# A change to a kernel

A Trainium2 kernel in raw Bass. Each change is traced through the code before it is run; then its result is given, and at the end why.

## The inputs

From the reference program:

~~~python
D_MODEL = 2048
BATCH = 1
SEQ = 512
DEPTH = 2
N_MIXERS = 2
N_ATTN_LAYERS = (DEPTH + 1) // 2
N_LRU_LAYERS = DEPTH // 2
HEAD_DIM = 64
N_HEADS = D_MODEL // HEAD_DIM
N_KV_HEADS = N_HEADS // 8
GROUP = N_HEADS // N_KV_HEADS
WINDOW = 128
BLOCK = 128
Q_W = N_HEADS * HEAD_DIM
KV_W = N_KV_HEADS * HEAD_DIM
ATTN_IN_W = Q_W + 2 * KV_W + Q_W
LRU_W = D_MODEL
LRU_BLOCK_W = 256
N_LRU_BLOCKS = LRU_W // LRU_BLOCK_W
CONV_W = 4
C_RG = 8.0
LRU_IN_W = 2 * LRU_W
NORM_EPS = 1e-6
MASK_VALUE = -1e30
kernel_name = "hybrid_swa_sink_rglru_interleaved"
_drawn_inputs = setup_inputs
def setup_inputs(seed: int = 0) -> dict:
    key = jax.random.key(seed)
    ks = jax.random.split(key, 16)
    f32 = jnp.float32
    nrm = lambda k, shape, fan_in: jax.random.normal(k, shape, f32) * (fan_in ** -0.5)
    x = jax.random.normal(ks[0], (BATCH, SEQ, D_MODEL), f32)
    norm_pre = 1.0 + 0.05 * jax.random.normal(ks[1], (DEPTH, D_MODEL), f32)
    norm_post = 1.0 + 0.05 * jax.random.normal(ks[2], (DEPTH, D_MODEL), f32)
    attn_w_in = nrm(ks[3], (N_ATTN_LAYERS, D_MODEL, ATTN_IN_W), D_MODEL)
    attn_w_out = nrm(ks[4], (N_ATTN_LAYERS, Q_W, D_MODEL), Q_W)
    attn_sinks = 0.5 * jax.random.normal(ks[5], (N_ATTN_LAYERS, N_HEADS), f32)
    lru_w_in = nrm(ks[6], (N_LRU_LAYERS, D_MODEL, LRU_IN_W), D_MODEL)
    lru_conv_w = nrm(ks[7], (N_LRU_LAYERS, CONV_W, LRU_W), CONV_W)
    lru_conv_b = 0.01 * jax.random.normal(ks[8], (N_LRU_LAYERS, LRU_W), f32)
    lru_w_a = nrm(ks[9], (N_LRU_LAYERS, N_LRU_BLOCKS, LRU_BLOCK_W, LRU_BLOCK_W), LRU_BLOCK_W)
    lru_b_a = 0.01 * jax.random.normal(ks[10], (N_LRU_LAYERS, N_LRU_BLOCKS, LRU_BLOCK_W), f32)
    lru_w_x = nrm(ks[11], (N_LRU_LAYERS, N_LRU_BLOCKS, LRU_BLOCK_W, LRU_BLOCK_W), LRU_BLOCK_W)
    lru_b_x = 0.01 * jax.random.normal(ks[12], (N_LRU_LAYERS, N_LRU_BLOCKS, LRU_BLOCK_W), f32)
    u = jax.random.uniform(ks[13], (N_LRU_LAYERS, LRU_W), f32, 0.9, 0.999)
    a0 = u ** (1.0 / C_RG)
    lru_lambda = jnp.log(a0) - jnp.log1p(-a0)
    lru_w_out = nrm(ks[14], (N_LRU_LAYERS, LRU_W, D_MODEL), LRU_W)
    return {
        "x": x, "norm_pre": norm_pre, "norm_post": norm_post,
        "attn_w_in": attn_w_in, "attn_w_out": attn_w_out, "attn_sinks": attn_sinks,
        "lru_w_in": lru_w_in, "lru_conv_w": lru_conv_w, "lru_conv_b": lru_conv_b,
        "lru_w_a": lru_w_a, "lru_b_a": lru_b_a, "lru_w_x": lru_w_x, "lru_b_x": lru_b_x,
        "lru_lambda": lru_lambda, "lru_w_out": lru_w_out,
    }
def setup_inputs(seed=0):
    import zlib
    import numpy as np
    out = dict(_drawn_inputs(seed))
    spreads = {}
    factors = {'attn_sinks': 3.428, 'lru_b_a': 50.218, 'lru_b_x': 24.845}
    for name, (base, spread) in spreads.items():
        noise = np.random.default_rng([zlib.crc32(name.encode()), seed]).standard_normal(out[name].shape)
        drawn = base * np.exp(spread * noise) if base else spread * noise
        out[name] = __import__('jax').numpy.asarray(drawn.astype(out[name].dtype))
    for name, factor in factors.items():
        out[name] = (out[name] * factor).astype(out[name].dtype)
    return out
~~~

## The kernel

This version passes the check below. Parts that the changes do not touch are left out, as marked.

~~~python
from contextlib import ExitStack
import concourse.bass as bass
from concourse import mybir
F32 = mybir.dt.float32
F32R = mybir.dt.float32r
ALU = mybir.AluOpType
ACT = mybir.ActivationFunctionType
AX_X = mybir.AxisListType.X
ds = bass.ds
P = 128
SEQ = 512
D = 2048
KT = D // P
ST = SEQ // P
HEAD = 64
HEADS = D // HEAD
KV_HEADS = HEADS // 8
KV_W = KV_HEADS * HEAD
CHUNKS = D // 256
NB = SEQ // P
EPS = 1e-6
MASKED = -1e30
CONV = 4
LRU_BW = 256
DEPTH = 4
LRU_DEPTH = 3
U_V, U_K, U_Q = 0, 4, 8
U_ATT = 12
U_O1 = U_ATT + 8 * CHUNKS - 4
U_LRU = U_O1 + 40
U_O2 = U_LRU + 9 * CHUNKS
UNITS = U_O2 + 40
ATT_STEPS = {1: [("S", 0)], 3: [("S", 1)], 5: [("T", 0, 1)], 6: [("S", 2)], 7: [("V", 0), ("T", 1, 0)],
             8: [("T", 1, 1)], 9: [("S", 3)], 10: [("V", 1), ("T", 2, 0)], 11: [("T", 2, 1)],
             13: [("V", 2), ("T", 3, 0)], 14: [("T", 3, 1)], 15: [("V", 3)]}
TOGETHER = 5
EARLY = 3
ROOTS = ([("x", st) for st in range(4)]
         + [("A", 0), ("A", 1), ("B", 0), ("B", 1), ("A", 2), ("A", 3), ("B", 2), ("B", 3)]
         + [("C", st) for st in range(4)])
def t_index(c, b, k):
    return 7 * c + (0 if b == 0 else 2 * b - 1 + k)
def root_count(kind, st):
    return ROOTS.index((kind, st)) + 1
def depth(u):
    return DEPTH if u < U_LRU + 4 or u > U_O2 + 2 else LRU_DEPTH
def slot(u):
    return (u - U_LRU) % LRU_DEPTH if U_LRU + 4 <= u < U_O2 else u % DEPTH
def landed(u):
    n = 0
    for v in range(u + 1):
        if slot(v) == slot(u):
            n += 16
            if U_LRU <= v < U_O2 and (v - U_LRU) % 9 == 8:
                n += 16
    return n
def build(nc, x, norm_pre, norm_post, w_in, w_out, sinks, l_in, conv_w, conv_b, w_a, b_a, w_x, b_x,
          lam, l_out, out):
    ctx = ExitStack()
    with ctx:
        base = (nc.sbuf_base + 63) // 64 * 64
        cursor = [base]
        def place(name, shape, dt, at=None):
            size = 4
            for n in shape[1:]:
                size *= n
            if at is None:
                at = cursor[0]
                cursor[0] += (size + 31) // 32 * 32
            return nc.alloc_sbuf_tensor_at(name, shape, dt, offset=at)
        def sem(name):
            return ctx.enter_context(nc.semaphore(name))
# ... lines 73 to 87 left out
        stat = place("stat", [P, 128], F32)
# ... lines 89 to 98 left out
        K = 1024
# ... lines 100 to 108 left out
        y2 = place("y2", [P, ST, D], F32, y_at)
# ... lines 110 to 129 left out
        bank = [ctx.enter_context(nc.psum_tensor(f"bank{i}", [P, 512], F32)) for i in range(8)]
# ... lines 131 to 150 left out
        rstd_done = sem("rstd_done")
        scaled_done = sem("scaled_done")
        hg_done = sem("hg_done")
        h_ready = sem("h_ready")
# ... lines 155 to 188 left out
        mix_lo = sem("mix_lo")
        o_done = sem("o_done")
        o_copied = sem("o_copied")
        o_squared = sem("o_squared")
        xb_proj = sem("xb_proj")
        conv_begun = sem("conv_begun")
        conv_tap = sem("conv_tap")
        xc_hi_done = sem("xc_hi_done")
        xc_lo_done = sem("xc_lo_done")
        lgate_proj = sem("lgate_proj")
        lgate_tanh = sem("lgate_tanh")
        lgate_ready = sem("lgate_ready")
        ri_proj = sem("ri_proj")
        r_done = sem("r_done")
        i_done = sem("i_done")
        t_done = sem("t_done")
        root_t_done = sem("root_t_done")
        one_plus_t = sem("one_plus_t")
        q_recip = sem("q_recip")
        b_step = sem("b_step")
        a_done = sem("a_done")
        ix_done = sem("ix_done")
        scan_done = sem("scan_done")
        lmix_ready = sem("lmix_ready")
        stored = sem("stored")
        LAM, B_A, B_X, CONV_B, CONV_W = 0, 16, 32, 48, 64
        def w_unit(w, row0, kts, col0, cols):
            return w[ds(row0, kts * P), ds(col0, cols)].rearrange("(k p) n -> p k n", p=P)
        def bcast(ap, shape):
            return ap.to_broadcast(shape)
        block = ctx.enter_context(nc.Block())
        @block.sync
        def _(sp):
            def load(s, u, free_after, src, parts=1):
                if free_after is not None:
                    sp.wait_ge(lo_done, free_after)
                dst = raw[:, s, :].rearrange("p (k n) -> p k n", n=src[0].shape[2])
                at = 0
                for part in src:
                    k = part.shape[1]
                    sp.dma_start(dst[:, at:at + k, :], part).then_inc(raw_landed[s], 16)
                    at += k
            def free(u):
                return u - depth(u) + 1 if u >= depth(u) else None
            def load_x(st):
                sp.dma_start(h[:, st, :], x[st * P:(st + 1) * P, :]).then_inc(x_landed[st], 16)
            def load_kv(u0, j, col0):
                load(slot(u0 + j), u0 + j, free(u0 + j), [w_unit(w_in, j * 512, 4, col0, 256)])
            sp.dma_start(gain_row[:], norm_pre[0:1, :]).then_inc(row_landed, 16)
            load_x(0)
            load_kv(U_V, 0, D + KV_W)
# ... lines 240 to 244 left out
            load_x(3)
            sp.dma_start(nsink[:], sinks.to_broadcast([P, HEADS])).then_inc(small_landed, 16)
            rows = [(lam, LAM, 1), (b_a, B_A, 1), (b_x, B_X, 1), (conv_b, CONV_B, 1), (conv_w, CONV_W, CONV)]
            for v, r0, n in rows:
                sp.dma_start(vec_rows[r0:r0 + n * KT, :], v).then_inc(small_landed, 16)
            for j in range(4):
                load_kv(U_K, j, D)
            for j in range(4):
                load_kv(U_Q, j, 0)
            def att_units(i, last):
                g0 = D + 2 * KV_W
                for p in range(4 if last else 8):
                    u = U_ATT + 8 * i + p
                    src = w_unit(w_in, (p % 4) * 512, 4, g0 + 256 * i if p < 4 else 256 * i + 256, 256)
                    load(p % DEPTH, u, u - DEPTH + 1, [src])
            with sp.Fori(0, CHUNKS - 1) as i:
                att_units(i, False)
            att_units(CHUNKS - 1, True)
            def out_units(w, u0):
                def chunk(n, u0n, frees):
                    for p in range(8):
                        if isinstance(n, int) and n == 0 and p == 3 and u0 == U_O2:
                            sp.wait_ge(lmix_ready, CHUNKS - 1)
                        load(p % DEPTH, u0n + p, frees(p), [w_unit(w, p * 256, 2, 512 * n, 512)])
                chunk(0, u0, lambda p: free(u0 + p))
                with sp.Fori(1, 3) as n:
                    chunk(n, u0 + 8 * n, lambda p: u0 + 8 * n + p - DEPTH + 1)
                for half in range(2):
                    chunk(3, u0 + 24 + 8 * half, lambda p: free(u0 + 24 + 8 * half + p))
            out_units(w_out, U_O1)
            def lru_units(j, last):
                for p in range(5 if last else 9):
                    u = U_LRU + 4 + 9 * j + p
                    if p < 4:
                        src = [w_unit(l_in, p * 512, 4, D + 256 * j, 256)]
                    elif p == 4:
                        src = [w_unit(w_a, LRU_BW * j, 2, 0, 256), w_unit(w_x, LRU_BW * j, 2, 0, 256)]
                    else:
                        src = [w_unit(l_in, (p - 5) * 512, 4, 256 * j + 256, 256)]
                    load((4 + p) % LRU_DEPTH, u, u - LRU_DEPTH + 1, src)
            for j in range(4):
                load(slot(U_LRU + j), U_LRU + j, free(U_LRU + j), [w_unit(l_in, j * 512, 4, 0, 256)])
            with sp.Fori(0, CHUNKS - 1) as j:
                lru_units(j, False)
            lru_units(CHUNKS - 1, True)
            out_units(l_out, U_O2)
            for st in range(ST):
                for half in range(2):
                    sp.wait_ge(h_ready, 4 * (ST + st) + 2 * half + 2)
                    cols = slice(half * D // 2, (half + 1) * D // 2)
                    sp.dma_start(out[st * P:(st + 1) * P, cols], h[:, st, cols]).then_inc(stored, 16)
            sp.wait_ge(stored, 32 * ST)
        @block.gpsimd
        def _(pool):
            nc.gpsimd.memset(ones_row[:], 1.0).then_inc(consts_ready, 1)
            nc.gpsimd.memset(ident[:], 0.0).then_inc(consts_ready, 1)
            nc.gpsimd.memset(mask[:], 0.0).then_inc(consts_ready, 1)
            nc.gpsimd.memset(eps[:], EPS).then_inc(consts_ready, 1)
            pool.wait_ge(consts_ready, 4)
            nc.gpsimd.affine_select(out=ident[:], in_=ident[:], compare_op=ALU.not_equal, fill=1.0, base=0,
                                    pattern=[[-1, P]], channel_multiplier=1).then_inc(consts_ready, 1)
            nc.gpsimd.affine_select(out=mask[:], in_=mask[:], compare_op=ALU.is_ge, fill=MASKED, base=-1,
                                    pattern=[[1, 2 * P]], channel_multiplier=-1).then_inc(consts_ready, 1)
            pool.wait_ge(consts_ready, 6)
            nc.gpsimd.affine_select(out=mask[:], in_=mask[:], compare_op=ALU.is_ge, fill=MASKED, base=P,
                                    pattern=[[-1, 2 * P]], channel_multiplier=1).then_inc(consts_ready, 1)
            nc.gpsimd.memset(stat[:, 127:128], 0.0).then_inc(mix_ready, 1)
            nc.gpsimd.memset(stat[:, 125:126], 0.0).then_inc(ix_done, 1)
            def gate_mix(c):
                pool.wait_ge(pv_read, 4 * c + 4)
                pool.wait_ge(gate_ready, c + 2)
                nc.gpsimd.tensor_tensor(mix[:, ds(2 * c, 2), :], mix[:, ds(2 * c, 2), :], gate[:], ALU.mult)\
                    .then_inc(mix_ready, 1)
            with pool.Fori(0, CHUNKS - 1) as c:
                gate_mix(c)
            gate_mix(CHUNKS - 1)
            pool.wait_ge(mix_ready, CHUNKS + 1)
            pool.dma_start(gain_post[:], norm_post[0:1, :].to_broadcast([P, D])).then_inc(post_landed, 16)
            for st in range(2):
                pool.dma_start(x_again[st][:], x[st * P:(st + 1) * P, :]).then_inc(again_landed[st], 16)
            pool.wait_ge(mix_lo, CHUNKS)
            pool.dma_start(gain_pre[:], norm_pre[1:2, :].to_broadcast([P, D])).then_inc(pre2_landed, 16)
            pool.wait_ge(pre2_landed, 16)
            for st in range(ST):
                if st >= 2:
                    pool.wait_ge(u_turned, 4 * (ST + st - 1))
                for j in range(4):
                    cols = slice(512 * j, 512 * j + 512)
                    pool.wait_ge(h_ready, 4 * st + j + 1)
                    nc.gpsimd.tensor_tensor(un[:, st % 2, cols], h[:, st, cols], gain_pre[:, cols], ALU.mult)\
                        .then_inc(hg_done, 1)
                if st < 2:
                    pool.dma_start(x_again[st][:], x[(st + 2) * P:(st + 3) * P, :]).then_inc(again_landed[st], 16)
            def lru_product(j):
                pool.wait_ge(i_done, j + 1)
                nc.gpsimd.tensor_tensor(ig[:], ig[:], xc[:], ALU.mult).then_inc(ix_done, 1)
            with pool.Fori(0, CHUNKS - 1) as j:
                lru_product(j)
            lru_product(CHUNKS - 1)
            pool.wait_ge(lmix_ready, CHUNKS)
            pool.dma_start(gain_post[:], norm_post[1:2, :].to_broadcast([P, D])).then_inc(post_landed, 16)
        @block.scalar
        def _(act):
            def split_hi(s, u, landed_at, used):
                act.wait_ge(raw_landed[s], landed_at)
                if used is not None:
                    act.wait_ge(weights_used, used)
                nc.scalar.activation(w_hi[:, s, :], raw[:, s, :], ACT.Copy).then_inc(hi_done, 1)
            def split(u):
                split_hi(slot(u), u, landed(u), u - depth(u) + 1 if u >= depth(u) else None)
            def norm_turned(m, groups=range(4)):
                st = m % ST
                for j in groups:
                    g = 4 * m + j
                    act.wait_ge(u_turned, g + 1)
                    nc.scalar.activation(u_hi[:, 4 * j:4 * j + 4, st * P:(st + 1) * P],
                                         bank[4 + j][:].rearrange("p (k s) -> p k s", k=4), ACT.Copy)\
                        .then_inc(u_hi_done, 1)
            def norm_root(st):
                act.wait_ge(x_landed[st], 16)
                nc.scalar.activation(square[:], h[:, st, :], ACT.Square, accum_out=stat[:, 2 * st:2 * st + 1])\
                    .then_inc(sq_done, 1)
                act.wait_ge(sq_done, st + 1)
                nc.scalar.activation(stat[:, 2 * st + 1:2 * st + 2], stat[:, 2 * st:2 * st + 1], ACT.Sqrt,
                                     bias=eps[:, 0:1], scale=1.0 / D).then_inc(root_done, 1)
            act.wait_ge(consts_ready, 4)
            nc.scalar.activation(stat[:, 124:125], eps[:, 0:1], ACT.Sqrt)
            norm_root(0)
            split(U_V)
            norm_turned(0, range(2))
            split(U_V + 1)
            norm_turned(0, range(2, 4))
            norm_root(1)
            split(U_V + 2)
            split(U_V + 3)
            norm_turned(1)
            norm_root(2)
            norm_turned(2)
            norm_root(3)
            norm_turned(3)
            for j in range(7):
                split(U_K + j)
            act.wait_ge(weights_used, U_K + 4)
            for t in range(2):
                for half in range(2):
                    nc.scalar.activation(kc[64 * half:64 * half + 64, 2 * t + 1, :],
                                         bank[4 + t][64:128, :], ACT.Copy).then_inc(k_kept, 1)
            def kg_build(c, group):
                act.wait_ge(k_kept, 8)
                nc.scalar.activation(kg_hi[:], kc[:, group, :], ACT.Copy).then_inc(kg_hi_done, 1)
            def v_build(c, group):
                act.wait_ge(v_kept, 4)
                nc.scalar.activation(v_both[:, :, 0:HEAD], vc[:, :, ds(group * HEAD, HEAD)], ACT.Copy)\
                    .then_inc(v_hi_done, 1)
            def q_kept(c):
                for t in range(2):
                    if t == 0:
                        act.wait_ge(q_proj, c + 1)
                    else:
                        act.wait_ge(weights_used, U_Q + 4 + 8 * c)
                    for odd in range(2):
                        rows = slice(HEAD * odd, HEAD * odd + HEAD)
                        nc.scalar.activation(q_both[rows, 2 * t + odd, :], bank[t][rows, :], ACT.Copy,
                                             scale=HEAD ** -0.5).then_inc(q_hi_done, 1)
            kg_build(0, 0)
            v_build(0, 0)
# ... lines 411 to 416 left out
            def exps(c, b):
                e = 4 * c + b
                w = P if b == 0 else 2 * P
                act.wait_ge(shift_done, e + 1)
                for hd in range(4):
                    nc.scalar.activation(probs[:, b % 2, hd, 0:w], probs[:, b % 2, hd, 0:w], ACT.Exp,
                                         bias=shift[:, b % 2, hd:hd + 1],
                                         accum_out=row_sum[:, b % 2, hd:hd + 1]).then_inc(exp_done, 1)
                act.wait_ge(sink_shift_done, e + 1)
                nc.scalar.activation(sink_exp[:, b % 2, :], sink_shift[:, b % 2, :], ACT.Exp).then_inc(exp_done, 1)
            def att_slot(c, s):
                for step in ATT_STEPS.get(s, ()):
                    if step[0] == "T":
                        _, b, k = step
                        act.wait_ge(p_turned, t_index(c, b, k) + 1)
                        if b:
                            act.wait_ge(pv_done, 4 * c + b)
                        nc.scalar.activation(pt_hi[:, k, :], bank[6][:], ACT.Copy).then_inc(pt_hi_done, 1)
                    elif step[0] == "V":
                        act.wait_ge(pv_done, 4 * c + step[1] + 1)
                        nc.scalar.activation(pv_low[:], bank[7][HEAD:P, :], ACT.Copy).then_inc(pv_low_kept, 1)
                for step in ATT_STEPS.get(s - 1, ()):
                    if step[0] == "S":
                        exps(c, step[1])
            def mix_split(layer, w):
                act.wait_ge(lmix_ready if layer else mix_ready, w + (1 if layer else 2))
                act.wait_ge(weights_used, (U_O2 - 1 if layer else U_O1) - 3 + w // 2)
                nc.scalar.activation(u_hi[:, 2 * w:2 * w + 2, :], mix[:, 2 * w:2 * w + 2, :], ACT.Copy)\
                    .then_inc(mix_hi, 1)
            def keep_gate(c):
                act.wait_ge(mix_ready, c + 1)
                for t in range(2):
                    if t == 0:
                        act.wait_ge(gate_proj, c + 1)
                    else:
                        act.wait_ge(weights_used, U_ATT + 4 + 8 * c)
                    nc.scalar.activation(gate[:, t, :], bank[2 + t][:], ACT.Tanh, scale=0.5).then_inc(gate_tanh, 1)
            def att_body(c, last):
                for s in range(8 if last else 16):
# ... lines 456 to 478 left out
            def squares(layer, st, n):
                u0 = U_O2 if layer else U_O1
                if isinstance(n, int) and n == 3:
                    if st % 2:
                        act.wait_ge(weights_used, u0 + 24 + 8 * (st // 2) + 8)
                    else:
                        act.wait_ge(o_done, 11 * layer + 10 + st // 2)
                elif st == ST - 1:
                    act.wait_ge(weights_used, u0 + 8 * n + 8)
                else:
                    act.wait_ge(o_done, 11 * layer + 3 * n + st + 1)
                nc.scalar.activation(dump[:], bank[st][:], ACT.Square,
                                     accum_out=stat[:, ds(8 + 4 * st + n, 1)]).then_inc(o_squared, 1)
                act.wait_ge(o_squared, 16 * layer + 4 * n + st + 1)
            def root(kind, st):
                n = root_count(kind, st)
                act.wait_ge(sum_done, n - ST)
                nc.scalar.activation(stat[:, 80 + n:81 + n], stat[:, 60 + n:61 + n], ACT.Sqrt,
                                     bias=eps[:, 0:1], scale=1.0 / D).then_inc(root_done, 1)
            def residual_squares(st):
                for j in range(4):
                    act.wait_ge(h_ready, 4 * st + j + 1)
                    nc.scalar.activation(dump[:], h[:, st, 512 * j:512 * j + 512], ACT.Square,
                                         accum_out=stat[:, 100 + 4 * st + j:101 + 4 * st + j]).then_inc(sq_done, 1)
                    act.wait_ge(sq_done, ST + 4 * st + j + 1)
            def out_phase(layer, u0, extra):
                kind = "C" if layer else "A"
                for p in range(EARLY * layer, 8):
                    extra(p)
                    if p < 6:
                        mix_split(layer, p + 2)
                    split(u0 + p + 3)
                with act.Fori(1, 3) as n:
                    for p in range(8):
                        if p == 0:
                            for st in range(ST):
                                squares(layer, st, n - 1)
                        u = u0 + 8 * n + p + 3
                        s = (u0 + p + 3) % DEPTH
                        split_hi(s, u, 32 * n + landed(u0 + 8 + p + 3) - 32, u - DEPTH + 1)
                for p in range(8):
                    if p == 0:
                        for st in range(ST):
                            squares(layer, st, 2)
                    split(u0 + 24 + p + 3)
                first = u0 + 32
                squares(layer, 0, 3)
                squares(layer, 1, 3)
                split(first + 3)
                root(kind, 0)
                root(kind, 1)
                split(first + 4)
                if layer == 0:
                    residual_squares(0)
                    root("B", 0)
                split(first + 5)
                split(first + 6)
                split(first + 7)
                if layer == 0:
                    residual_squares(1)
                    root("B", 1)
                    split(U_LRU)
                squares(layer, 2, 3)
                root(kind, 2)
                if layer == 1:
                    squares(layer, 3, 3)
                    root(kind, 3)
                    return
                norm_turned(ST)
                norm_turned(ST + 1)
                split(U_LRU + 1)
                squares(layer, 3, 3)
                split(U_LRU + 2)
                root(kind, 3)
                residual_squares(2)
                root("B", 2)
                split(U_LRU + 3)
                residual_squares(3)
                root("B", 3)
                norm_turned(ST + 2)
                norm_turned(ST + 3)
            def att_tail(p):
                for s in (8 + 2 * p, 9 + 2 * p):
                    att_slot(CHUNKS - 1, s)
            out_phase(0, U_O1, att_tail)
            for p in range(1, 3):
                split(U_LRU + p + 3)
            def lru_body(j, last):
                def next_split(p):
                    if last:
                        split(U_LRU + 4 + 9 * j + p + 2)
                        return
                    u = U_LRU + 4 + 9 * j + p + 2
                    s = (4 + p + 2) % LRU_DEPTH
                    k0 = landed(U_LRU + 4 + p + 2)
                    per = landed(U_LRU + 13 + p + 2) - k0
                    split_hi(s, u, k0 + per * j, u - LRU_DEPTH + 1)
                def column(v, t):
                    return vec[:, ds(v + 2 * j + t, 1)]
                act.wait_ge(vec_ready, 1)
                act.wait_ge(ix_done, j + 1)
                for t in range(2):
                    if t == 0:
                        act.wait_ge(xb_proj, j + 1)
                    else:
                        act.wait_ge(weights_used, U_LRU + 4 + 9 * j)
                    nc.scalar.activation(xc[:, t, :], bank[t][:], ACT.Identity, bias=column(CONV_B, t),
                                         scale=column(CONV_W + 3 * KT, t)).then_inc(conv_begun, 1)
                next_split(0)
                act.wait_ge(conv_tap, 6 * j + 6)
                nc.scalar.activation(xc_hi[:], xc[:], ACT.Copy).then_inc(xc_hi_done, 1)
                for p in (1, 2, 3):
                    next_split(p)
                silu = lgate_last if last else lgate
                for t in range(2):
                    if t == 0 and not last:
                        act.wait_ge(lgate_proj, j + 1)
                    else:
                        act.wait_ge(weights_used, U_LRU + 8 + 9 * j)
                    nc.scalar.activation(silu[:, t, :], bank[2 + t][:], ACT.Tanh, scale=0.5)\
                        .then_inc(lgate_tanh, 1)
                next_split(4)
# ... lines 601 to 607 left out
                for t in range(2):
                    if t == 0:
                        act.wait_ge(ri_proj, 3 * j + 3)
                    else:
                        act.wait_ge(weights_used, U_LRU + 9 + 9 * j)
                    ins = nc.scalar.activation(ig[:, t, :], bank[6 + t][:], ACT.Sigmoid, bias=column(B_X, t))
                ins.then_inc(i_done, 1)
# ... lines 615 to 623 left out
                act.wait_ge(t_done, 2 * j + 2)
                nc.scalar.activation(bt[:], rg[:], ACT.Sqrt, scale=4.0).then_inc(root_t_done, 1)
                if last:
                    for p in range(3, EARLY + 2):
# ... lines 628 to 638 left out
        def _(dve):
            def split_lo(s, u):
                dve.wait_ge(hi_done, u + 1)
                nc.vector.tensor_tensor(w_lo[:, s, :], raw[:, s, :], w_hi[:, s, :].bitcast(F32), ALU.subtract)\
                    .then_inc(lo_done, 1)
            def split(u):
                split_lo(slot(u), u)
            def norm_turned(m, groups=range(4)):
                st = m % ST
                for j in groups:
                    g = 4 * m + j
                    at = u_lo[:, 4 * j:4 * j + 4, st * P:(st + 1) * P]
                    dve.wait_ge(u_hi_done, g + 1)
                    nc.vector.tensor_tensor(at, bank[4 + j][:].rearrange("p (k s) -> p k s", k=4),
                                            u_hi[:, 4 * j:4 * j + 4, st * P:(st + 1) * P].bitcast(F32),
                                            ALU.subtract).then_inc(u_lo_done, 1)
            def reciprocal_root(kind, st, column):
                n = root_count(kind, st)
                rstd = stat[:, 40 + n:41 + n]
                dve.wait_ge(root_done, n)
                nc.vector.reciprocal(rstd, stat[:, column:column + 1]).then_inc(rstd_done, 1)
                dve.wait_ge(rstd_done, n)
                return rstd
            def norm_x(st):
# ... lines 663 to 676 left out
            def keep_gain(j):
                dve.wait_ge(gain_spread, j + 1)
                nc.vector.tensor_copy(gain_pre[:, 512 * j:512 * j + 512], bank[j][:]).then_inc(gain_kept, 1)
            nc.vector.memset(stat[:, 126:127], 0.0).then_inc(gate_ready, 1)
            norm_x(0)
            split(U_V)
# ... lines 683 to 690 left out
            def keep_values(b):
                if b < NB - 1:
                    dve.wait_ge(v_proj, b + 1)
                else:
                    dve.wait_ge(weights_used, U_V + 4)
                nc.vector.tensor_scalar(vc[:, b, :], bank[b][:, 0:KV_W], 0.5, None, ALU.mult).then_inc(v_kept, 1)
            norm_turned(2)
            norm_x(3)
# ... lines 699 to 714 left out
                def step(ins):
                    n[0] += 1
                    ins.then_inc(soft_step, 1)
                    dve.wait_ge(soft_step, n[0])
# ... lines 719 to 732 left out
            def kg_build(c, group):
                dve.wait_ge(kg_hi_done, c + 1)
                nc.vector.tensor_tensor(kg_lo[:], kc[:, group, :], kg_hi[:].bitcast(F32), ALU.subtract)\
                    .then_inc(kg_lo_done, 1)
            def v_build(c, group):
                dve.wait_ge(v_hi_done, c + 1)
                nc.vector.tensor_tensor(v_both[:, :, HEAD:P], vc[:, :, ds(group * HEAD, HEAD)],
                                        v_both[:, :, 0:HEAD].bitcast(F32), ALU.subtract).then_inc(v_lo_done, 1)
            def q_kept(c):
                for hd in range(4):
                    high = slice(HEAD * (hd % 2), HEAD * (hd % 2) + HEAD)
                    low = slice(HEAD - HEAD * (hd % 2), 2 * HEAD - HEAD * (hd % 2))
                    dve.wait_ge(q_hi_done, 4 * c + hd + 1)
                    nc.vector.scalar_tensor_tensor(out=q_both[low, hd, :], in0=bank[hd // 2][high, :],
                                                   scalar=HEAD ** -0.5, in1=q_both[high, hd, :].bitcast(F32),
                                                   op0=ALU.mult, op1=ALU.subtract).then_inc(q_lo_done, 1)
            kg_build(0, 0)
            v_build(0, 0)
# ... lines 751 to 754 left out
            nc.vector.scalar_tensor_tensor(out=soft[:, 0, :], in0=lamv, scalar=-1.0, in1=lamv,
                                           op0=ALU.mult, op1=ALU.min).then_inc(soft_step, 1)
            nc.vector.tensor_scalar(nsink[:], nsink[:], -1.0, None, ALU.mult).then_inc(soft_step, 1)
            split(U_Q + 4)
            softplus()
# ... lines 760 to 796 left out
            def att_slot(c, s):
                for step in ATT_STEPS.get(s, ()):
# ... lines 799 to 803 left out
                    elif step[0] == "V":
                        b = step[1]
                        dve.wait_ge(pv_low_kept, 4 * c + b + 1)
                        for half in range(2):
                            high, low = (at.rearrange("p (t e q) -> p t e q", t=2, e=2)[:, :, half, :]
                                         for at in (bank[7][0:HEAD, :], pv_low[:]))
                            rows = slice(HEAD * half, HEAD * half + HEAD)
                            ins = nc.vector.tensor_tensor(mix[rows, ds(2 * c, 2), b * P:(b + 1) * P], high, low,
                                                          ALU.add)
                        ins.then_inc(pv_read, 1)
                for step in ATT_STEPS.get(s - 2, ()):
# ... lines 815 to 819 left out
            def mix_split(layer, w):
                dve.wait_ge(mix_hi, CHUNKS * layer + w + 1)
                nc.vector.tensor_tensor(u_lo[:, 2 * w:2 * w + 2, :], mix[:, 2 * w:2 * w + 2, :],
                                        u_hi[:, 2 * w:2 * w + 2, :].bitcast(F32), ALU.subtract).then_inc(mix_lo, 1)
            def keep_gate(c):
                for t in range(2):
                    dve.wait_ge(gate_tanh, 2 * c + t + 1)
                    ins = nc.vector.scalar_tensor_tensor(out=gate[:, t, :], in0=gate[:, t, :], scalar=1.0,
                                                         in1=bank[2 + t][:], op0=ALU.add, op1=ALU.mult)
                ins.then_inc(gate_ready, 1)
            def att_body(c, last):
# ... lines 831 to 841 left out
                    if s == 8:
                        keep_gate(c)
                if not last:
                    kg_build(c + 1, (c + 1) // 2)
                    q_kept(c + 1)
                    v_build(c + 1, (c + 1) // 2)
            with dve.Fori(0, CHUNKS - 1) as c:
                att_body(c, False)
            att_body(CHUNKS - 1, True)
            def copies(layer, st, n):
                y = h if layer == 0 else y2
                dve.wait_ge(o_squared, 16 * layer + 4 * n + st + 1)
                nc.vector.tensor_tensor(y[:, st, ds(512 * n, 512)], bank[st][:], gain_post[:, ds(512 * n, 512)],
                                        ALU.mult).then_inc(o_copied, 1)
            def total(kind, st, first):
                n = root_count(kind, st)
                nc.vector.tensor_reduce(stat[:, 60 + n:61 + n], stat[:, first:first + 4], AX_X, ALU.add)\
                    .then_inc(sum_done, 1)
            def output_total(layer, st):
                dve.wait_ge(o_squared, 16 * layer + 12 + st + 1)
                total("C" if layer else "A", st, 8 + 4 * st)
            def output_root(layer, st):
                kind = "C" if layer else "A"
                return reciprocal_root(kind, st, 80 + root_count(kind, st))
            def residual(layer, st, rstd):
                dve.wait_ge(o_copied, 16 * layer + 13 + st)
                if layer == 0:
                    dve.wait_ge(again_landed[st % 2], 16 * (st // 2 + 1))
                for j in range(4):
                    cols = slice(512 * j, 512 * j + 512)
                    y, other = (y2[:, st, cols], h[:, st, cols]) if layer else (h[:, st, cols], x_again[st % 2][:, cols])
                    nc.vector.scalar_tensor_tensor(out=h[:, st, cols], in0=y, scalar=rstd, in1=other,
                                                   op0=ALU.mult, op1=ALU.add).then_inc(h_ready, 1)
            def input_total(st):
                dve.wait_ge(sq_done, ST + 4 * st + 4)
                total("B", st, 100 + 4 * st)
            def next_norm(st):
                rstd = reciprocal_root("B", st, 80 + root_count("B", st))
                for j in range(4):
                    at = un[:, st % 2, 512 * j:512 * j + 512]
                    dve.wait_ge(hg_done, 4 * st + j + 1)
                    nc.vector.tensor_scalar(at, at, rstd, None, ALU.mult).then_inc(un_ready, 1)
            def out_phase(layer, u0, extra):
                for p in range(EARLY * layer, 8):
                    extra(p)
                    if p < 6:
                        mix_split(layer, p + 2)
                    split(u0 + p + 3)
                dve.wait_ge(post_landed, 16 * (layer + 1))
                with dve.Fori(1, 3) as n:
                    for p in range(8):
                        if p == 0:
                            for st in range(ST):
                                copies(layer, st, n - 1)
                        split_lo((u0 + p + 3) % DEPTH, u0 + 8 * n + p + 3)
                for p in range(8):
                    if p == 0:
                        for st in range(ST):
                            copies(layer, st, 2)
                    split(u0 + 24 + p + 3)
                first = u0 + 32
                copies(layer, 0, 3)
                copies(layer, 1, 3)
                split(first + 3)
                output_total(layer, 0)
                output_total(layer, 1)
                rstds = [output_root(layer, st) for st in range(2)]
                split(first + 4)
                residual(layer, 0, rstds[0])
                if layer == 0:
                    input_total(0)
                split(first + 5)
                residual(layer, 1, rstds[1])
                split(first + 6)
                split(first + 7)
                if layer == 0:
                    next_norm(0)
                    input_total(1)
                    split(U_LRU)
                    next_norm(1)
                copies(layer, 2, 3)
                output_total(layer, 2)
                rstd = output_root(layer, 2)
                if layer == 1:
                    residual(layer, 2, rstd)
                    copies(layer, 3, 3)
                    output_total(layer, 3)
                    residual(layer, 3, output_root(layer, 3))
                    return
                norm_turned(ST)
                residual(layer, 2, rstd)
                norm_turned(ST + 1)
                split(U_LRU + 1)
                copies(layer, 3, 3)
                output_total(layer, 3)
                split(U_LRU + 2)
                residual(layer, 3, output_root(layer, 3))
                input_total(2)
                split(U_LRU + 3)
                next_norm(2)
                input_total(3)
                next_norm(3)
                norm_turned(ST + 2)
                norm_turned(ST + 3)
            def att_tail(p):
                for s in (8 + 2 * p, 9 + 2 * p):
                    att_slot(CHUNKS - 1, s)
            out_phase(0, U_O1, att_tail)
            for p in range(1, 3):
                split(U_LRU + p + 3)
            def lru_body(j, last):
                def next_split(p):
                    split_lo((4 + p + 2) % LRU_DEPTH if not last else slot(U_LRU + 4 + 9 * j + p + 2),
                             U_LRU + 4 + 9 * j + p + 2)
                dve.wait_ge(conv_begun, 2 * j + 2)
                for back in (1, 2, 3):
                    if back > 1:
                        dve.wait_ge(conv_tap, 6 * j + 2 * back - 2)
                    for t in range(2):
                        nc.vector.scalar_tensor_tensor(
                            out=xc[:, t, back:SEQ], in0=bank[t][:, 0:SEQ - back],
                            scalar=vec[:, ds(CONV_W + (3 - back) * KT + 2 * j + t, 1)], in1=xc[:, t, back:SEQ],
                            op0=ALU.mult, op1=ALU.add).then_inc(conv_tap, 1)
                next_split(0)
                dve.wait_ge(xc_hi_done, j + 1)
# ... lines 967 to 970 left out
                for t in range(2):
                    dve.wait_ge(lgate_tanh, 2 * j + t + 1)
                    nc.vector.scalar_tensor_tensor(out=silu[:, t, :], in0=silu[:, t, :], scalar=1.0,
                                                   in1=bank[2 + t][:], op0=ALU.add, op1=ALU.mult)\
                        .then_inc(lgate_ready, 1)
                next_split(4)
# ... lines 977 to 979 left out
                dve.wait_ge(t_done, 2 * j + 2)
                nc.vector.tensor_scalar(decay[:], rg[:], 1.0, None, ALU.add).then_inc(one_plus_t, 1)
                if last:
                    split(U_O2 + 2)
# ... lines 984 to 995 left out
                dve.wait_ge(root_t_done, j + 1)
                nc.vector.tensor_tensor(bt[:], bt[:], decay[:], ALU.mult).then_inc(b_step, 1)
                dve.wait_ge(b_step, 2 * j + 1)
                nc.vector.tensor_scalar(decay[:], decay[:], 2.0, -1.0, ALU.mult, ALU.add).then_inc(a_done, 1)
                if last:
                    split(U_O2 + EARLY + 2)
                else:
                    next_split(7)
                dve.wait_ge(ix_done, j + 2)
                nc.vector.tensor_tensor(bt[:], bt[:], ig[:], ALU.mult).then_inc(b_step, 1)
                dve.wait_ge(a_done, j + 1)
                dve.wait_ge(b_step, 2 * j + 2)
# ... lines 1008 to 1014 left out
                nc.vector.scalar_tensor_tensor(out=mix[:, ds(2 * j, 2), :], in0=rg[:], scalar=0.5, in1=silu[:],
                                               op0=ALU.mult, op1=ALU.mult).then_inc(lmix_ready, 1)
            with dve.Fori(0, CHUNKS - 1) as j:
                lru_body(j, False)
# ... lines 1019 to 1021 left out
        def _(pe):
            def weights(s):
                return (w_hi[:, s, :].rearrange("p (k n) -> p k n", n=256),
                        w_lo[:, s, :].rearrange("p (k n) -> p k n", n=256))
            def three(out_ap, lhs_hi, lhs_lo, rhs_hi, rhs_lo, start, stop, shared=False):
                pe.matmul(out_ap, lhs_hi, rhs_hi, start=start, stop=False, skip_group_check=shared)
                pe.matmul(out_ap, lhs_hi, rhs_lo, start=False, stop=False, skip_group_check=shared)
                return pe.matmul(out_ap, lhs_lo, rhs_hi, start=False, stop=stop, skip_group_check=shared)
            def project_half(s, part, tile, half):
                hi, lo = weights(s)
                tokens = slice(256 * half, 256 * half + 256)
                for kk in range(4):
                    kt = 4 * part + kk
                    cols = slice(tile * P, (tile + 1) * P)
                    ins = three(bank[tile][:, tokens], hi[:, kk, cols], lo[:, kk, cols], u_hi[:, kt, tokens],
                                u_lo[:, kt, tokens], kt == 0 and half == 0, kt == KT - 1 and half == 1,
                                shared=True)
                return ins
            def project(s, part, banks, tile):
                hi, lo = weights(s)
                for kk in range(4):
                    kt = 4 * part + kk
                    cols = slice(tile * P, (tile + 1) * P)
                    ins = three(bank[banks + tile][:], hi[:, kk, cols], lo[:, kk, cols], u_hi[:, kt, :],
                                u_lo[:, kt, :], kt == 0, kt == KT - 1)
                return ins
            def turn(m, groups=range(4)):
                for j in groups:
                    g = 4 * m + j
                    pe.wait_ge(un_ready, g + 1)
                    if g >= 4:
                        pe.wait_ge(u_lo_done, g - 3)
                    for k in range(4):
                        ins = pe.transpose(bank[4 + j][:, k * P:(k + 1) * P],
                                           un[:, m % 2, (4 * j + k) * P:(4 * j + k + 1) * P], ident[:])
                    ins.then_inc(u_turned, 1)
# ... lines 1058 to 1110 left out
            def turn_probs(c, b, k):
                if b == 0 or k == 0:
                    pe.wait_ge(probs_ready, 4 * c + b + 1)
                if b:
                    pe.wait_ge(pt_lo_done, t_index(c, b, k))
                at = 0 if b == 0 else k * P
                for hd in range(4):
                    ins = pe.transpose(bank[6][:, hd * P:(hd + 1) * P], probs[:, b % 2, hd, at:at + P], ident[:])
                ins.then_inc(p_turned, 1)
            def weigh_values(c, b):
                if b == 0:
                    pe.wait_ge(v_lo_done, c + 1)
                    pe.wait_ge(mix_ready, c + 1)
                else:
                    pe.wait_ge(pv_read, 4 * c + b)
                pe.wait_ge(pt_lo_done, t_index(c, b, 1) + 1)
                for k in ((1,) if b == 0 else (0, 1)):
                    kb = b - 1 + k
                    pe.matmul(bank[7][:], v_both[:, kb, :], pt_hi[:, k, :], start=b == 0 or k == 0, stop=False)
                    ins = pe.matmul(bank[7][:], v_both[:, kb, :], pt_lo[:, k, :], start=False, stop=k == 1)
                ins.then_inc(pv_done, 1)
            def att_slot(c, s):
                for step in ATT_STEPS.get(s, ()):
                    if step[0] == "S":
                        scores(c, step[1])
                    elif step[0] == "T":
                        turn_probs(c, step[1], step[2])
                    else:
                        weigh_values(c, step[1])
# ... lines 1140 to 1171 left out
            def out_phase(layer, u0):
# ... lines 1173 to 1176 left out
                    def attention(st, p=p):
                        if layer == 0 and p == 0 and st == 1:
                            pe.wait_ge(gate_ready, CHUNKS + 1)
                        if layer == 0 and st % 2 and p < 4:
                            att_slot(CHUNKS - 1, 8 + 2 * p + st // 2)
                    out_unit((u0 + p) % DEPTH, p, range(ST), attention)
                with pe.Fori(1, 3) as n:
                    for p in range(8):
                        pe.wait_ge(lo_done, u0 + 8 * n + p + 1)
                        if p == 0:
                            pe.wait_ge(o_copied, b0 + 4 * n - 3)
                        def copied(st, p=p):
                            if p == 0 and st < ST - 1:
                                pe.wait_ge(o_copied, b0 + 4 * n - 3 + st + 1)
                        out_unit((u0 + p) % DEPTH, p, range(ST), copied)
                for half in range(2):
                    for p in range(8 if half == 0 else TOGETHER):
                        pe.wait_ge(lo_done, u0 + 24 + 8 * half + p + 1)
                        if p == 0:
                            pe.wait_ge(o_copied, b0 + 10 + 2 * half)
                        out_unit((u0 + p) % DEPTH, p, range(2 * half, 2 * half + 2), lambda st: None)
                for p in range(TOGETHER, 8):
# ... lines 1199 to 1208 left out
            for j in range(4):
                pe.wait_ge(u_lo_done, 4 * (ST + 1) + j + 1)
                pe.wait_ge(lo_done, U_LRU + j + 1)
                for tile in range(2):
                    project_half(slot(U_LRU + j), j, tile, 0)
# ... lines 1214 to 1223 left out
            def lru_body(j, last):
                for p in range(5 if last else 9):
                    s = (4 + p) % LRU_DEPTH
                    pe.wait_ge(lo_done, U_LRU + 4 + 9 * j + p + 1)
                    if p == 4:
                        pe.wait_ge(xc_lo_done, j + 1)
# ... lines 1230 to 1257 left out
def program(nc, a, out):
    rows = lambda ap, spec, **k: ap.rearrange(spec, **k)
    build(
        nc,
        rows(a["x"], "b s d -> (b s) d"), a["norm_pre"], a["norm_post"],
        rows(a["attn_w_in"], "a k n -> (a k) n"), rows(a["attn_w_out"], "a k n -> (a k) n"), a["attn_sinks"],
        rows(a["lru_w_in"], "a k n -> (a k) n"),
        rows(a["lru_conv_w"], "a c (t p) -> (a c t) p", p=P), rows(a["lru_conv_b"], "a (t p) -> (a t) p", p=P),
        rows(a["lru_w_a"], "a g i o -> (a g i) o"), rows(a["lru_b_a"], "a g (t p) -> (a g t) p", p=P),
        rows(a["lru_w_x"], "a g i o -> (a g i) o"), rows(a["lru_b_x"], "a g (t p) -> (a g t) p", p=P),
        rows(a["lru_lambda"], "a (t p) -> (a t) p", p=P),
        rows(a["lru_w_out"], "a k n -> (a k) n"),
        rows(out, "b s d -> (b s) d"),
    )
INPUTS = ["x", "norm_pre", "norm_post", "attn_w_in", "attn_w_out", "attn_sinks", "lru_w_in", "lru_conv_w",
          "lru_conv_b", "lru_w_a", "lru_b_a", "lru_w_x", "lru_b_x", "lru_lambda", "lru_w_out"]
def kernel(**inputs):
# ... lines 1275 to 1279 left out
    for name in INPUTS:
        a = np.ascontiguousarray(inputs[name])
        arrays[f"in_{name}"] = a
        args[name] = nc.dram_tensor(f"in_{name}", a.shape, mybir.dt.from_np(a.dtype), kind="ExternalInput").ap()
    out = nc.dram_tensor("out", (1, SEQ, D), F32, kind="ExternalOutput").ap()
# ... lines 1285 to 1287 left out
~~~

## The check

Each version is built for the chip and then run in the instruction-level simulator with its race detector on. The run must end, and the outputs must be finite and agree with the reference within bounds. A version can fail by a data race, a semaphore race, a deadlock, NaN or inf, wrong values, a read of memory that it has not written, or a refusal by the build. The simulator fills memory that was never written with NaN and refuses most reads of bytes that still belong to an earlier tile.

## Change 1, to the kernel above

~~~diff
--- before.py
+++ after.py
@@ -210,6 +210,8 @@
         ix_done = sem("ix_done")
         scan_done = sem("scan_done")
         lmix_ready = sem("lmix_ready")
+        last_part_scaled = sem("last_part_scaled")
+        last_part_ready = sem("last_part_ready")
         stored = sem("stored")
         LAM, B_A, B_X, CONV_B, CONV_W = 0, 16, 32, 48, 64
         def w_unit(w, row0, kts, col0, cols):
@@ -288,12 +290,20 @@
                 lru_units(j, False)
             lru_units(CHUNKS - 1, True)
             out_units(l_out, U_O2)
-            for st in range(ST):
+            def store(st, col0, cols):
+                at = slice(col0, col0 + cols)
+                sp.dma_start(out[st * P:(st + 1) * P, at], h[:, st, at]).then_inc(stored, 16)
+            for st in range(ST - 1):
                 for half in range(2):
                     sp.wait_ge(h_ready, 4 * (ST + st) + 2 * half + 2)
-                    cols = slice(half * D // 2, (half + 1) * D // 2)
-                    sp.dma_start(out[st * P:(st + 1) * P, cols], h[:, st, cols]).then_inc(stored, 16)
-            sp.wait_ge(stored, 32 * ST)
+                    store(st, half * D // 2, D // 2)
+            for j in (0, 1, 3, 2):
+                if j == 3:
+                    sp.wait_ge(last_part_ready, 1)
+                else:
+                    sp.wait_ge(h_ready, 4 * (2 * ST - 1) + j + 1)
+                store(ST - 1, 512 * j, 512)
+            sp.wait_ge(stored, 16 * (2 * (ST - 1) + 4))
         @block.gpsimd
         def _(pool):
             nc.gpsimd.memset(ones_row[:], 1.0).then_inc(consts_ready, 1)
@@ -343,6 +353,9 @@
             lru_product(CHUNKS - 1)
             pool.wait_ge(lmix_ready, CHUNKS)
             pool.dma_start(gain_post[:], norm_post[1:2, :].to_broadcast([P, D])).then_inc(post_landed, 16)
+            pool.wait_ge(last_part_scaled, 1)
+            at = h[:, ST - 1, 1536:D]
+            nc.gpsimd.tensor_tensor(at, at, y2[:, ST - 1, 1536:D], ALU.add).then_inc(last_part_ready, 1)
         @block.scalar
         def _(act):
             def split_hi(s, u, landed_at, used):
@@ -527,32 +540,37 @@
                 split(first + 3)
                 root(kind, 0)
                 root(kind, 1)
-                split(first + 4)
+                for p in range(4, 7):
+                    split(first + p)
                 if layer == 0:
                     residual_squares(0)
                     root("B", 0)
-                split(first + 5)
-                split(first + 6)
                 split(first + 7)
                 if layer == 0:
+                    split(U_LRU)
                     residual_squares(1)
                     root("B", 1)
-                    split(U_LRU)
+                    norm_turned(ST)
                 squares(layer, 2, 3)
                 root(kind, 2)
                 if layer == 1:
                     squares(layer, 3, 3)
                     root(kind, 3)
+                    n = root_count(kind, 3)
+                    act.wait_ge(rstd_done, n)
+                    act.wait_ge(o_copied, 32)
+                    at = y2[:, ST - 1, 1536:D]
+                    nc.scalar.activation(at, at, ACT.Copy, scale=stat[:, 40 + n:41 + n])\
+                        .then_inc(last_part_scaled, 1)
                     return
-                norm_turned(ST)
                 norm_turned(ST + 1)
                 split(U_LRU + 1)
                 squares(layer, 3, 3)
                 split(U_LRU + 2)
                 root(kind, 3)
+                split(U_LRU + 3)
                 residual_squares(2)
                 root("B", 2)
-                split(U_LRU + 3)
                 residual_squares(3)
                 root("B", 3)
                 norm_turned(ST + 2)
@@ -863,11 +881,11 @@
             def output_root(layer, st):
                 kind = "C" if layer else "A"
                 return reciprocal_root(kind, st, 80 + root_count(kind, st))
-            def residual(layer, st, rstd):
+            def residual(layer, st, rstd, parts=range(4)):
                 dve.wait_ge(o_copied, 16 * layer + 13 + st)
                 if layer == 0:
                     dve.wait_ge(again_landed[st % 2], 16 * (st // 2 + 1))
-                for j in range(4):
+                for j in parts:
                     cols = slice(512 * j, 512 * j + 512)
                     y, other = (y2[:, st, cols], h[:, st, cols]) if layer else (h[:, st, cols], x_again[st % 2][:, cols])
                     nc.vector.scalar_tensor_tensor(out=h[:, st, cols], in0=y, scalar=rstd, in1=other,
@@ -907,18 +925,19 @@
                 output_total(layer, 1)
                 rstds = [output_root(layer, st) for st in range(2)]
                 split(first + 4)
+                split(first + 5)
                 residual(layer, 0, rstds[0])
+                split(first + 6)
                 if layer == 0:
                     input_total(0)
-                split(first + 5)
+                split(first + 7)
                 residual(layer, 1, rstds[1])
-                split(first + 6)
-                split(first + 7)
                 if layer == 0:
                     next_norm(0)
+                    split(U_LRU)
                     input_total(1)
-                    split(U_LRU)
                     next_norm(1)
+                    norm_turned(ST)
                 copies(layer, 2, 3)
                 output_total(layer, 2)
                 rstd = output_root(layer, 2)
@@ -926,9 +945,8 @@
                     residual(layer, 2, rstd)
                     copies(layer, 3, 3)
                     output_total(layer, 3)
-                    residual(layer, 3, output_root(layer, 3))
+                    residual(layer, 3, output_root(layer, 3), range(3))
                     return
-                norm_turned(ST)
                 residual(layer, 2, rstd)
                 norm_turned(ST + 1)
                 split(U_LRU + 1)
~~~

### Trace

1. Hunks in order.
   - Two semaphores are added, `last_part_scaled` and `last_part_ready`.
   - SP: the stores of st 0..2 keep their halves. The store of st 3 becomes four 512-column parts in order 0, 1, 3, 2, and the final `stored` total changes.
   - GpSimd: one closing add on `h[:, 3, 1536:2048]` and `y2[:, 3, 1536:2048]`.
   - ACT `out_phase`: splits `first + 4..6` are grouped, `split(U_LRU)` and `norm_turned(ST)` move earlier, `split(U_LRU + 3)` moves before `residual_squares(2)`, and layer 1 gains an in-place scaled Copy on `y2`.
   - DVE: `residual` takes `parts`. Splits move around residuals and totals, `norm_turned(ST)` moves before `copies(layer, 2, 3)`, and the last residual does only parts 0..2.

2. SP counts. Layer 0 raises `h_ready` by 16, and layer 1 by 12 for st 0..2 and 3 for st 3, ending at 31. For st 0 the waits are 4\*4+2=18 and 20; for st 2 they are 26 and 28. For st 3, j=0 waits 4\*7+1=29, j=1 waits 30, j=2 waits 31. The value 32 never arrives and nothing printed asks for it, since j=3 uses `last_part_ready`. The DMAs number 6+4=10, so `stored` ends at 160, and 16\*(2\*3+4)=160. Every row and column of `out` is written once.

3. Can SP stall at j=3, placed before j=2? It waits for GpSimd, which waits for ACT, which needs `rstd_done` 16 and `o_copied` 32. Both are raised by DVE without any wait on SP's stores. The chain ends.

4. ACT's new Copy. `ROOTS` has 4+8+4=16 entries, so `root_count("C", 3)` is 16 and the scale is `stat[:, 56:57]`. `reciprocal_root` writes `stat[:, 40 + n:41 + n]`, the same column, and increments `rstd_done`. DVE waits after each reciprocal, so 16 names the last one. `copies(1, 3, 3)` is the 32nd `o_copied`: 16 per layer. It writes `y2[:, 3, 1536:2048]`, exactly the scaled region. Both inputs have therefore landed. The Trainium skill's ScalarE page allows a `[128,1]` pointer operand as scale, and Copy carries no pointer bias here. fp32 in SBUF, in place, is elementwise.

5. Do DVE and ACT touch the same bytes of `y2` together? `residual(1, 3, ..., range(3))` reads columns 0..1535; ACT writes 1536..2047. They are disjoint. The squares of layer 1 read `bank[st]`, not `y2`.

6. GpSimd add. `pool.wait_ge(last_part_scaled, 1)` is met by the Copy's own completion, so `y2` is scaled. The other operand, `h[:, 3, 1536:D]`, was last written by layer 0's `residual`, its 16th `h_ready`. GpSimd waited for `4 * st + j + 1` = 16 in its own st=3 loop. ACT's reader, `residual_squares(3)`, is followed by `act.wait_ge(sq_done, ...)`, long before the Copy. DVE's layer-1 st 3 no longer touches part 3. SP stores that part only after `last_part_ready`. Both operands are SBUF. The result is h + y·rstd, with `gain_post` already multiplied into y by `copies`, as in the old expression.

7. Layer 0, ACT and DVE rendezvous after `split(first + 3)`.
   - ACT: root A0, A1; splits 4, 5, 6; squares of h 0; root B0; split 7; split U_LRU; squares of h 1; root B1; norm_turned(4); squares(2, 3).
   - DVE: totals and roots A0, A1; splits 4, 5; residual 0; split 6; total B0; split 7; residual 1; next_norm 0; split U_LRU; total B1; next_norm 1; norm_turned(4); copies(2, 3).
   - `residual_squares(0)` needs residual 0, which needs ACT splits only up to 5. Total B0 needs the squares, which follow ACT split 6. DVE split 7 needs ACT split 7, after root B0, whose sum DVE made before it. DVE split U_LRU needs ACT's, placed before `residual_squares(1)`; that one needs residual 1, placed before DVE's split U_LRU. No circle appears.

8. Root indices: A0=5, A1=6, B0=7, B1=8, A2=9. DVE totals, ACT roots and reciprocals all keep that order, so `sum_done` at n−4, `root_done` and `rstd_done` name the right item.

9. Is `split(U_LRU)` too early for its slot? `U_LRU = U_O1 + 40 = first + 8`, and `depth(U_LRU)` is 4, so ACT waits `weights_used` for `first + 5`. PE runs units 0..4 for both tiles in the printed loop (`TOGETHER` = 5), needing `lo_done` up to `first + 5`. DVE has split 0..4 before residual 0. SP's load of U_LRU waits `lo_done` `first + 5`, likewise met. Units 5..7 are not needed. ACT split 6 asks only `first + 3`, and split 7 `first + 4`.

10. `split(U_LRU + 3)` on ACT asks `weights_used` U_LRU. `squares(0, 3, 3)`, earlier on ACT, already waited `u0 + 40`, the same number. Its load waits `lo_done` U_LRU, met by split 7. DVE takes its own split after `input_total(2)`, which needs ACT's squares 2, after ACT's split; those need residual 2, earlier on DVE. This orders cleanly.

11. Moved `norm_turned(ST)`. Could the overwritten `u_hi`, `u_lo` still be read by the output product? It writes tokens 0..127, st 0. Half 0 of the last chunk handles st 0 and 1, and ACT's `squares(layer, 1, 3)` waited `weights_used` `u0 + 32` before, so those reads ended. The remaining PE work is on st 2 and 3. The body of `out_unit` is left out; the old version already wrote st 0 tokens while st 3 was unfinished, which fits a token slice per st. DVE writes `u_lo` after `u_hi_done`, which carries the ordering.

12. Can the moved block hang? ACT needs `u_turned` 17..20. `turn(4)` waits `un_ready` 17..20, from DVE `next_norm(0)`, and `u_lo_done` 13..16, from norm_turned(3). Neither lies behind `copies(0, 2, 3)`. PE's exact place for `turn` is among left-out lines 1199-1208; if tile 2's units 5..7 come first, they need `lo_done` `first + 8`, which split 7 gave. `next_norm(1)` precedes, waiting `hg_done` 8, for which GpSimd needs `h_ready` 8 only; its st=2 wait on `u_turned` 20 comes later. Transposes use banks 4..7 while tiles 2 and 3 use banks 2 and 3, so banks do not meet.

13. Layer 1 splits. ACT's order is unchanged: 4, 5, 6, 7. DVE takes 5 before residual 0 and 6, 7 before residual 1. Each waits `hi_done` u+1 in unchanged unit order, so `lo_done` still names units correctly.

14. Weighing. The riskiest new access is GpSimd's in-place add on the last quarter of `h`; `pool.wait_ge(last_part_scaled, 1)` with its earlier `h_ready` 16 closes the inputs and `last_part_ready` closes the store. What remains open is PE's unseen turn placement, where no printed wait points to a cycle. The forecast is that the version passes.

Verdict before the run: it passes the check (chance of passing: 90 in 100).

### Result

The version passed the check.

## Why change 1 passed

A near version was refused by the build:

~~~text
ValueError: I-691: Engine Pool is invalid for TensorScalarPtr instruction. Must be DVE. A scalar_tensor_tensor runs only on the Vector engine (DVE), and the compiler refuses the program. Use nc.vector.scalar_tensor_tensor
  line 1299, in kernel: program(nc, args, out)
  line 1274, in program: build(
  line 306, in build: @block.gpsimd
  line 358, in _: nc.gpsimd.scalar_tensor_tensor(out=h[:, ST - 1, 1536:D], in0=y2[:, ST - 1, 1536:D],
~~~

From that version to this one:

~~~diff
--- before.py
+++ after.py
@@ -211,4 +211,5 @@
         scan_done = sem("scan_done")
         lmix_ready = sem("lmix_ready")
+        last_part_scaled = sem("last_part_scaled")
         last_part_ready = sem("last_part_ready")
         stored = sem("stored")
@@ -353,10 +354,7 @@
             pool.wait_ge(lmix_ready, CHUNKS)
             pool.dma_start(gain_post[:], norm_post[1:2, :].to_broadcast([P, D])).then_inc(post_landed, 16)
-            n = root_count("C", ST - 1)
-            pool.wait_ge(o_copied, 32)
-            pool.wait_ge(rstd_done, n)
-            nc.gpsimd.scalar_tensor_tensor(out=h[:, ST - 1, 1536:D], in0=y2[:, ST - 1, 1536:D],
-                                           scalar=stat[:, 40 + n:41 + n], in1=h[:, ST - 1, 1536:D],
-                                           op0=ALU.mult, op1=ALU.add).then_inc(last_part_ready, 1)
+            pool.wait_ge(last_part_scaled, 1)
+            at = h[:, ST - 1, 1536:D]
+            nc.gpsimd.tensor_tensor(at, at, y2[:, ST - 1, 1536:D], ALU.add).then_inc(last_part_ready, 1)
         @block.scalar
         def _(act):
@@ -559,4 +557,10 @@
                     squares(layer, 3, 3)
                     root(kind, 3)
+                    n = root_count(kind, 3)
+                    act.wait_ge(rstd_done, n)
+                    act.wait_ge(o_copied, 32)
+                    at = y2[:, ST - 1, 1536:D]
+                    nc.scalar.activation(at, at, ACT.Copy, scale=stat[:, 40 + n:41 + n])\
+                        .then_inc(last_part_scaled, 1)
                     return
                 norm_turned(ST + 1)
~~~

It most easily broke at the last quarter of `h` for the final row tile. The old DVE instruction computed h + y·rstd in one `scalar_tensor_tensor`. GpSimd now finishes that quarter.

The near version gave Pool the whole instruction, `nc.gpsimd.scalar_tensor_tensor(...)`. The build refused it: "Engine Pool is invalid for TensorScalarPtr instruction. Must be DVE." That rule comes from the message.

This version splits the work. ACT scales `y2` in place with `scale=stat[:, 40 + n:41 + n]`, a per-partition pointer scale that the Trainium skill's ScalarE page allows. Pool is left with `nc.gpsimd.tensor_tensor(at, at, y2[:, ST - 1, 1536:D], ALU.add)`, two SBUF tensors and no scalar. `gate_mix` already runs a Pool `tensor_tensor`.

The split adds a handover. ACT waits `rstd_done` 16 and `o_copied` 32, so the scale and the copied part exist. `pool.wait_ge(last_part_scaled, 1)` orders the add after the scaling, and SP stores that part only after `last_part_ready`. DVE's `range(3)` leaves those columns alone. `h_ready` therefore ends at 31, the highest value SP waits for, and the ten stores make 160.

The trace in hindsight. The forecast was right. Steps 4 to 6 decided it: scale column 56, `rstd_done` 16, `o_copied` 32, disjoint columns 1536 to 2047, then the add behind `last_part_scaled`. Step 6 checks that both operands are in SBUF but does not ask whether Pool may run the chosen instruction, which is what the near version failed on. Step 11 rested on the left-out `out_unit` and partly on the old version's behaviour; step 12 on the unseen place of `turn`. The pass settles both doubts for the simulator: no race on `u_hi` or `u_lo` and no hang from the earlier `norm_turned(ST)`. It settles neither on a chip (not run).

To carry over. When work moves from the Vector engine to GpSimd, check that Pool may run that instruction form: `scalar_tensor_tensor` is refused there. If it is split into a ScalarE scaling and a Pool `tensor_tensor` add, check the waits on the scale, the data and the handover, and recount the semaphore that lost an increment.
